# A change to a kernel

A Trainium2 kernel in raw Bass. Each change is traced through the code before it is run; then its result is given, and at the end why.

## The inputs

From the reference program:

~~~python
D_MODEL = 1024
BATCH = 1
SEQ = 1024
DEPTH = 1
HEAD_DIM = 64
DIL_GROUPS = ((128, 1), (512, 4), (2048, 16))
N_DIL_GROUPS = 3
A_HEADS_PER_GROUP = 4
A_HEADS = N_DIL_GROUPS * A_HEADS_PER_GROUP
A_WIDTH = A_HEADS * HEAD_DIM
A_OUT = A_HEADS_PER_GROUP * HEAD_DIM
SB_HEADS = 8
SB_WIDTH = SB_HEADS * HEAD_DIM
BLOCK = 128
ROPE_THETA = 10000.0
MEM_LEN = 256
X_HEADS = 4
X_HEAD_DIM = 128
X_WIDTH = X_HEADS * X_HEAD_DIM
D_FF = ((8 * D_MODEL // 3 + 127) // 128) * 128
CONV_WIDTH = 3
EPS = 1e-6
IN_COLS = 3 * A_WIDTH + 3 * SB_WIDTH + 2 * D_MODEL
CHUNK = 64
N_META = 16
Q_BLOCK = 128
NEG_INF = -1e30
ROPE_BASE = 10000.0
FOX_HEADS = 8
FOX_HEAD_DIM = D_MODEL // (2 * FOX_HEADS)
FOX_WIDTH = FOX_HEADS * FOX_HEAD_DIM
MLA_HEADS = 8
MLA_NOPE_DIM = 64
MLA_ROPE_DIM = 32
MLA_V_DIM = D_MODEL // (2 * MLA_HEADS)
MLA_Q_RANK = D_MODEL // 4
MLA_KV_RANK = D_MODEL // 8
MLA_QK_DIM = MLA_NOPE_DIM + MLA_ROPE_DIM
MLA_WIDTH = MLA_HEADS * MLA_V_DIM
D_IN = sum(IN_SPLITS)
def setup_inputs(seed=0):
    out = dict(first_inputs(seed))
    for name, value in second_inputs(seed + 1).items():
        if name != "x":
            out[name + "_2"] = value
    return out
def setup_inputs(seed=0):
    import zlib
    import numpy as np
    out = dict(_drawn_inputs(seed))
    spreads = {}
    factors = {'ln_mix_g': 3.94,
     'b_gate': 8.0,
     'ln_x_g': 8.0,
     'ln_mem_g': 8.0,
     'q_norm_2': 6.078,
     'kv_norm_2': 3.896,
     'ln_ffn_g': 5.76,
     'conv_b': 6.079}
    for name, (base, spread) in spreads.items():
        noise = np.random.default_rng([zlib.crc32(name.encode()), seed]).standard_normal(out[name].shape)
        drawn = base * np.exp(spread * noise) if base else spread * noise
        out[name] = __import__('jax').numpy.asarray(drawn.astype(out[name].dtype))
    for name, factor in factors.items():
        out[name] = (out[name] * factor).astype(out[name].dtype)
    return out
~~~

## The kernel

This version passes the check below. Parts that the changes do not touch are left out, as marked.

~~~python
from contextlib import ExitStack
import concourse.bass as bass
from concourse import mybir
F32 = mybir.dt.float32
F32R = mybir.dt.float32r
BF16 = mybir.dt.bfloat16
ACT = mybir.ActivationFunctionType
ALU = mybir.AluOpType
AX_X = mybir.AxisListType.X
P = 128
D = 1024
C = D // P
T = 1024
NT = T // P
HALF = 512
MEM = 256
META = 16
# ... lines 18 to 35 left out
class Stage:
    def __init__(self, prev, iters, jobs, units, tiles):
        self.iters, self.jobs, self.units, self.tiles = iters, jobs, units, tiles
        if prev is None:
            self.j0 = self.x0 = self.u0 = self.w0 = 0
        else:
            self.j0 = prev.j0 + prev.iters * len(prev.jobs)
            self.x0 = prev.x0 + prev.iters * prev.jobs.count("x")
            self.u0 = prev.u0 + prev.iters * prev.units
            self.w0 = prev.w0 + prev.iters * prev.tiles
        assert jobs.count("w") == tiles
        if iters > 1:
            assert len(jobs) % 2 == 0 and units % 4 == 0 and tiles % 2 == 0
    def slot(self, k):
        return (self.j0 + k) % 2
    def jobs_before(self, i, k):
        return (self.j0 + k) // 2 + i * (len(self.jobs) // 2)
    def done(self, i, k):
        kind = self.jobs[k]
        if kind == "w":
            return True, self.w0 + i * self.tiles + self.jobs[:k + 1].count("w")
        return False, self.x0 + i * self.jobs.count("x") + self.jobs[:k + 1].count("x")
    def bank(self, u):
        return (self.u0 + u) % 4
    def units_before(self, i, u):
        return (self.u0 + u) // 4 + i * (self.units // 4)
    def unit(self, i, u):
        return self.u0 + i * self.units + u
    def tile(self, i, w):
        return self.w0 + i * self.tiles + w
# ... lines 66 to 74 left out
NUP = 2 * D_FF // P
V_BGATE = 7 * C
V_CONVW = V_BGATE + 2 * C
V_CONVB = V_CONVW + 3 * 2 * D_FF // P
# ... lines 79 to 112 left out
def pair_order():
# ... lines 114 to 116 left out
    first = [[("p1m", h)] + [("p1", h, t, c) for t, c in chunks] for h in range(2)]
# ... lines 118 to 155 left out
def x_order():
# ... lines 157 to 172 left out
            if (h, x) == (0, 1):
                out.append(("mt", 1, unit))
                unit += 1
    out.append(("pv",) + second[-1])
# ... lines 177 to 185 stand in the diff
    st_a.append(Stage(st_a[0], 1, A_JOBS, A_UNITS, 9))
    st_sb = Stage(st_a[1], 2, list("wwwxo") * 2, 48, 6)
# ... lines 188 to 214 stand in the diff
    scratch_c = nc.dram_tensor("decay_rows", (2, 8, T + META), F32, kind="Internal").ap()
    scratch_h = nc.dram_tensor("residual_spill", (P, C * T), F32, kind="Internal").ap()
    with ExitStack() as ctx:
        def sem(name):
            return ctx.enter_context(nc.semaphore(name))
        def sb(name, shape, dt=F32, where=ctx):
            return where.enter_context(nc.sbuf_tensor(name, shape, dt))
        h_at = -(-nc.sbuf_base // 32) * 32
        hT = sb("hT", [P, C, T])
        NH = sb("NH", [P, C, T + META], F32R)
        NL = sb("NL", [P, C, T + META], F32R)
        w_raw = [sb(f"w_raw{s}", [P, 1024]) for s in range(2)]
        WH = [sb(f"w_high{s}", [P, 1024], F32R) for s in range(2)]
        WL = [sb(f"w_low{s}", [P, 1024], F32R) for s in range(2)]
        consts = sb("consts", [P, 2, P])
        ident, ones = consts[:, 0, :], consts[:, 1, :]
# ... lines 231 to 237 left out
        m_mla, m_mlaT = masks[:, 8, :], masks[:, 9, :]
        sel = sb("sel", [P, P], F32R)
        vecs = sb("vecs", [P, V_END])
        eps = sb("eps", [P, 1])
# ... lines 242 to 247 stand in the diff
        neg_tri, neg_ones = sums_w[:, 0, :], sums_w[:, 1, :]
        xkT = sb("xkT", [P, KV_CHUNKS, MEM], F32, first)
        xv = sb("xv", [P, 2, X_WIDTH], F32, first)
        with ExitStack() as s:
            masks_raw = sb("masks_raw", [P, 10 * P], F32, s)
            x_in = [sb(f"x_in{n}", [P, D], F32, s) for n in range(4)]
            memT = sb("memT", [P, C, MEM], F32, s)
            MH = sb("mem_high", [P, C, MEM], F32R, s)
            ML = sb("mem_low", [P, C, MEM], F32R, s)
# ... lines 257 to 285 left out
        with ExitStack() as s:
            YH = sb("y_high", [P, 6, T], F32R, s)
            YL = sb("y_low", [P, 6, T], F32R, s)
            mixH = sb("mix_high", [P, 1, T], F32R, s)
            mixL = sb("mix_low", [P, 1, T], F32R, s)
            sg = [sb(f"gate{n}", [P, T], F32, s) for n in range(2)]
        with ExitStack() as s:
            sq1 = [sb(f"sq_x{n}", [P, T], F32, s) for n in range(2)]
            nrm1 = [sb(f"nrm_x{n}", [P, T], F32, s) for n in range(2)]
            with ExitStack() as s2:
# ... lines 296 to 303 left out
                oH = sb("oH", [P, 2, T], F32R, s2)
                oL = sb("oL", [P, 2, T], F32R, s2)
            with ExitStack() as s2:
                cg = [sb(f"conv_gate{n}", [P, T], F32, s2) for n in range(2)]
                cv = [sb(f"conv_val{n}", [P, T], F32, s2) for n in range(2)]
                aH = sb("act_high", [P, 2, T], F32R, s2)
                aL = sb("act_low", [P, 2, T], F32R, s2)
        first.close()
        with ExitStack() as s:
# ... lines 313 to 324 left out
            uF = vtF = sb("uF", [P, T], F32, s)
            dF = sb("dF", [P, T], F32, s)
# ... lines 327 to 339 left out
        def over_h(name, shape):
            t_ = nc.alloc_sbuf_tensor_at(name, shape, F32R, offset=over[0])
# ... lines 342 to 353 left out
        ps = ctx.enter_context(nc.psum_tensor("ps", [P, 8, HALF], F32))
        pair = [ps[:, 2 * n:2 * n + 2, :].rearrange("p a b -> p (a b)") for n in range(2)]
        bank = [ps[:, 4 + n, :] for n in range(4)]
        c_landed = sem("c_landed")
        c_ready = sem("c_ready")
        x_landed = [sem(f"x_landed{n}") for n in range(4)]
        w_landed = [sem(f"w_landed{n}") for n in range(2)]
        w_high = sem("w_high_ready")
        w_ready = sem("w_ready")
        tile_done = sem("tile_done")
        job_done = sem("job_done")
# ... lines 365 to 370 stand in the diff
        a_q, a_row, a_pv, a_dve, a_y = (
            sem(x) for x in ("a_qk_ready", "a_shift_ready", "a_prob_used", "a_dve_step", "a_y_ready"))
        y_high, y_low, reloaded, g_t, g_h, g_m = (
            sem(x) for x in ("y_high_ready", "y_low_ready", "residual_reloaded", "mix_ready", "mix_high_ready",
                             "mix_low_ready"))
        w_part = sem("w_part_landed")
        x_neg, x_turned, x_pv, x_o, x_oh, x_ol = (
            sem(x) for x in ("x_minus_max_ready", "x_maxT_ready", "x_prob_used", "x_out_ready", "x_out_high_ready", "x_out_low_ready"))
        x_rows = [sem(f"x_rows_landed{h}") for h in range(2)]
        f_c, f_c1, f_act, f_prod, f_hi, f_lo = (
            sem(x) for x in ("conv_started", "conv_tap1", "silu_done", "act_ready", "act_high_ready",
                             "act_low_ready"))
        l_dve, l_act, l_cs, l_hl, l_spill = (
            sem(x) for x in ("decay_dve_step", "decay_act_step", "decay_scanned", "decay_split", "decay_spilled"))
        k_set, kx_in = sem("second_block_set"), [sem(f"key_rows_landed{h}") for h in range(2)]
        p_neg, p_turned, p_pv, p_den, p_u, p_dve, p_o, p_v = (
            sem(x) for x in ("p_minus_max_ready", "p_maxT_ready", "p_prob_used", "p_denominator_ready",
                             "p_numerator_ready", "p_dve_step", "p_out_ready", "p_v_ready"))
        p_exp, p_lo, p_vh, p_vm = (
            sem(x) for x in ("p_exp_done", "p_low_ready", "p_v_high_ready", "p_meta_v_high_ready"))
# ... lines 391 to 396 left out
        o_high, o_low, y_out, n_add = sem("o_high_ready"), sem("o_low_ready"), sem("y_ready"), sem("n_added")
# ... lines 398 to 400 left out
        s_abs, s_e, s_l, s_sp, s_tri, s_acc, s_pv, s_zero = (
            sem(x) for x in ("sb_minus_abs", "sb_exp", "sb_log", "sb_softplus_ready", "sb_sums_done",
                             "sb_carry_ready", "sb_weights_used", "sb_carry_zeroed"))
        s_hi, s_lo, s_qh, s_kh, s_set = (
            sem(x) for x in ("sb_soft_high_ready", "sb_soft_low_ready", "sb_query_high_ready", "sb_key_high_ready",
                             "sb_constants_set"))
        masks_cast = sem("masks_cast")
        def wait_done(eng, st, i, k):
            w, v = st.done(i, k)
            eng.wait_ge(tile_done if w else job_done, v)
        def wait_pair(eng, st, i, k):
            eng.wait_ge(job_free[st.slot(k)], st.jobs_before(i, k))
        def wait_freed(eng, st, i, k):
            eng.wait_ge(job_free[st.slot(k)], st.jobs_before(i, k) + 1)
# ... lines 415 to 417 left out
            eng.wait_ge(unit_free[st.bank(u)], st.units_before(i, u))
        def wait_unit(eng, st, i, u):
            eng.wait_ge(unit_done, st.unit(i, u) + 1)
        hv = hT[:, :, :]
# ... lines 422 to 436 stand in the diff
                   (NH[:, 2:3, 0:T], NL[:, 2:3, 0:T]), ud, ud),
            "kvm": (st_nkvm, lat[:, 2:3, T:T + META], META, vecs[:, V_KVN:V_KVN + 1], 128,
                    (NH[:, 2:3, T:T + META], NL[:, 2:3, T:T + META]), ud, ud),
            "post": (st_npost, yF[:, :, :], T, gain(6), D, "add", [oc(0), oc(1)], [oc(2), oc(3)]),
        }
        UPDATED = {"x": (st_g1, 0, 0), "ffn": (st_x[1], 0, 6), "fin": (st_f1, 0, 0)}
        NORM = {}
        n_calls = n_chunks = n_split = 0
        for name, norm in NORMS.items():
            NORM[name] = (n_calls, n_chunks, n_split)
# ... lines 447 to 452 stand in the diff
            cs, nt, rows = src.shape[1], max(width // P, 1), min(width, P)
            if base:
                act.wait_ge(sq_used, base)
            if sq_ is nrm_:
                act.wait_ge(n_lo, split)
# ... lines 458 to 465 stand in the diff
                nc.scalar.activation(sq_[c % 2][:, 0:width], src[:, c, :], ACT.Square).then_inc(n_sq, 1)
# ... lines 467 to 507 stand in the diff
                                        dst[0][:, c, :].bitcast(F32), ALU.subtract).then_inc(n_lo, 1)
            def add(c):
                dve.wait_ge(n_tmp, base + c + 1)
                nc.vector.tensor_tensor(hT[:, c, :], hT[:, c, :], nrm_[c % 2][:, 0:width], ALU.add).then_inc(n_add, 1)
            if split:
                dve.wait_ge(n_lo, split)
            for c in range(cs):
                if not isinstance(dst, str) and c >= 2:
                    dve.wait_ge(n_lo, split + c - 1)
                if dst == "add" and c >= 2:
# ... lines 518 to 532 stand in the diff
            return nc.tensor.matmul(o, wl, xh, start=False, stop=stop)
        def dense(pe, st, i, k, w, xh, xl, kc=C, width=T, ready=None, at=0, step=P, meta=None, parts=None):
            slot = (st.w0 + w) % 2
            pe.wait_ge(w_ready, st.tile(i, w) + 1)
            wait_pair(pe, st, i, k)
            part = lambda t, c: t[slot][:, at + c * step:at + c * step + P]
            if meta is not None:
                if ready is not None:
                    pe.wait_ge(n_lo, NORM["prem"][2] + C)
                o = meta[0][:, meta[1]:meta[1] + META]
                for c in range(kc):
                    mm = three(o, part(WH, c), part(WL, c), xh[:, c, T:T + META], xl[:, c, T:T + META],
                               c == 0, c == kc - 1)
                if len(meta) > 2:
                    mm.then_inc(meta[2], 1)
            for h0 in range(0, width, HALF):
                n = min(HALF, width - h0)
                for c in range(kc):
                    if ready is not None and h0 == 0:
                        pe.wait_ge(parts or n_lo, ready + c + 1)
# ... lines 553 to 562 stand in the diff
                nc.vector.tensor_tensor(hT[:, f, :], hT[:, f, :], pair[st.slot(k0 + f)], ALU.add)\
                    .then_inc(job_free[st.slot(k0 + f)], 1)
        def load_parts(sp, st, i, w, before, parts):
            slot = (st.w0 + w) % 2
            sp.wait_ge(w_ready, st.tile(i, w) - 1)
            sp.nop(nofuse=True)
            for dst, src in parts[:-1]:
                sp.dma_start(dst(w_raw[slot]), src).then_inc(w_part, 16)
            sp.wait_ge(w_part, (before + len(parts) - 1) * 16)
# ... lines 572 to 574 left out
        def cols(first, n, chunks=1, step=P):
            return lambda t: t[:, 0:chunks * step].rearrange("p (c n) -> p c n", c=chunks)[:, :, first:first + n]
        def load_tile(sp, st, i, w, *parts):
            slot = (st.w0 + w) % 2
            if not (isinstance(i, int) and st.tile(i, w) < 2):
                sp.wait_ge(w_ready, st.tile(i, w) - 1)
                sp.nop(nofuse=True)
            for first, n, src in parts:
                kc = src.shape[1]
# ... lines 584 to 588 left out
        XS, NM, KV, NX, SB = st_load, st_nmem, st_kv, st_nmix, st_sb
        SBU = sb_units()
        sb_first = lambda n: (SBU[n][2] % 4) * P if SBU[n][2] // 4 == SBU[n][1] else 0
        G0, G, G1, F0, FFN, F1, GT, FOX, LAT, MLA, OUT = st_g0, st_g, st_g1, st_f0, st_ffn, st_f1, st_gt, st_fox, st_lat, st_mla, st_out
# ... lines 593 to 605 left out
        def _(sp):
# ... lines 607 to 668 left out
            for k in range(4):
                up_tile(F0, 0, k, 0, k)
            with sp.Fori(0, FFN.iters) as i:
                up_tile(FFN, i, 0, i + 1, 0)
                down_tiles(FFN, i, 1, i)
                for k in range(1, 4):
                    up_tile(FFN, i, 2 + k, i + 1, k)
            down_tiles(F1, 0, 0, FFN.iters)
            with sp.Fori(0, GT.iters) as i:
# ... lines 678 to 684 stand in the diff
                    col = first + pb * P
                    load_tile(sp, FOX, pb // 2, 3 * (pb % 2) + n, (0, P, w_in2[:, :, col:col + P]))
            def maxima_rows(st, pb, rows):
                for h in range(2):
                    unit = [w[-1] for w in PO if w[:2] == ("mt", h)][0]
                    wait_unit_freed(sp, st, (pb % 4) // 2, 58 * (pb % 2) + unit)
                    for row_, part in ((rows[h][0], mtH), (rows[h][1], mtL)):
# ... lines 692 to 733 left out
        def _(pool):
            def split(slot, n):
# ... lines 736 to 774 left out
        def _(act):
# ... lines 776 to 889 left out
            def gates(st, i, k, n, x):
# ... lines 891 to 893 left out
                nc.scalar.activation(sg[x][:, :], pair[st.slot(k)], ACT.Sigmoid,
                                     bias=vecs[:, bass.ds(n + (V_BGATE + x * C), 1)]).then_inc(job_free[st.slot(k)], 1)
# ... lines 896 to 906 left out
            for p in range(2):
                X = st_x[p]
# ... lines 909 to 911 left out
                for what in XO:
                    if what[0] == "mt":
                        _, h, unit = what
# ... lines 915 to 918 left out
                    elif what[0] == "p2":
                        _, h, half, j, n, unit = what
# ... lines 921 to 929 left out
            def activations(st, i, job, n):
                def start(x, v):
# ... lines 932 to 936 left out
                    nc.scalar.activation((cv if v else cg)[x][:, :], pair[st.slot(k)], ACT.Identity,
                                         scale=vecs[:, bass.ds(n * 2 + (V_CONVW + 2 * NUP + ft), 1)],
                                         bias=vecs[:, bass.ds(n * 2 + (V_CONVB + ft), 1)]).then_inc(f_c, 1)
# ... lines 940 to 942 left out
                def high(x):
                    act.wait_ge(f_prod, n * 2 + (x + 1))
                    nc.scalar.activation(aH[:, x, :], cv[x][:, :], ACT.Copy).then_inc(f_hi, 1)
# ... lines 946 to 950 left out
                start(1, 1)
                silu(1)
                high(1)
            activations(F0, 0, lambda k: k, 0)
# ... lines 955 to 963 stand in the diff
                    act.nop(nofuse=True)
                    nc.scalar.activation(oT[:, bass.ds(i + 4 * x, 1), :].rearrange("p a b -> p (a b)"),
                                         pair[GT.slot(x)], ACT.Silu).then_inc(job_free[GT.slot(x)], 1)
            nc.scalar.preload_act_table_set("natural_log_exp_and_others")
# ... lines 968 to 970 left out
            nc.scalar.activation(lx[:, :], lx[:, :], ACT.Ln, bias=1.0).then_inc(l_act, 1)
# ... lines 972 to 981 left out
            def attend_act(st, i, q, pb, scale, k_u):
# ... lines 983 to 990 left out
                for what in PO:
                    if what[0] == "p2":
                        _, h, half, j, n, unit = what
                        b = st.bank(U + unit)
                        c0 = (j % 4) * P if j >= 0 and j // 4 == half else 0
                        rows = META if j < 0 else P
# ... lines 997 to 1007 left out
            with act.Fori(0, FOX.iters) as i:
                for q in range(2):
# ... lines 1010 to 1017 left out
                    for h in range(2):
                        rows = slice(HD * h, HD * h + HD)
# ... lines 1020 to 1070 left out
            with act.Fori(0, OUT.iters) as i:
                for x in range(2):
                    wait_done(act, OUT, i, x)
                    act.nop(nofuse=True)
                    nc.scalar.activation(yF[:, bass.ds(i * 2 + x, 1), :].rearrange("p a b -> p (a b)"),
                                         pair[OUT.slot(x)], ACT.Copy).then_inc(job_free[OUT.slot(x)], 1)
            for x in range(2):
                wait_freed(act, OUT, OUT.iters - 1, x)
            norm_act(act, "post")
            for t in range(NT):
# ... lines 1081 to 1083 left out
                nc.scalar.activation(oc(4 + t % 2), pair[st_st.slot(t)], ACT.Copy).then_inc(out_ready, 1)
                act.wait_ge(out_ready, t + 1)
                nc.scalar.sem_inc(job_free[st_st.slot(t)], 1)
        @block.vector
        def _(dve):
            dve.wait_ge(c_landed, 16 * 4)
            nc.vector.memset(eps[:, :], EPS)
            nc.vector.memset(sel[:, :].bitcast(F32), 0.0)
            for h in range(2):
                nc.vector.memset(shift[h][:, :].bitcast(F32), 0.0)
            nc.vector.tensor_copy(masks[:, :, :].rearrange("p a b -> p (a b)"), masks_raw[:, :]).then_inc(masks_cast, 1)
# ... lines 1095 to 1100 stand in the diff
                nc.vector.sem_inc(free, n)
            norm_dve(dve, "mem")
            norm_dve(dve, "mix")
            step = [0]
            def link(ins):
# ... lines 1106 to 1108 left out
            dve.wait_ge(tile_done, KV.w0 + KV.iters * KV.tiles)
# ... lines 1110 to 1156 left out
            def row(A, p, h):
                dve.wait_ge(a_rows[h], 48 * (p + 1))
                r0, r1, r2 = mrows
# ... lines 1160 to 1297 left out
            for p in range(2):
# ... lines 1299 to 1313 left out
                for what in XO:
                    if what[0] == "p1":
                        _, h, u, unit = what
# ... lines 1317 to 1323 left out
                    elif what[0] == "mt":
                        _, h, unit = what
# ... lines 1326 to 1337 left out
            def taps(st, i, job, n, x, v):
# ... lines 1339 to 1343 left out
                w0 = vecs[:, bass.ds(n * 2 + (V_CONVW + ft), 1)]
# ... lines 1345 to 1349 left out
            def products(st, i, job, n):
                def product(x):
                    dve.wait_ge(f_act, n * 2 + (x + 1))
                    wait_freed(dve, st, i, job(2 * x + 1))
                    nc.vector.tensor_tensor(cv[x][:, :], cv[x][:, :], cg[x][:, :], ALU.mult).then_inc(f_prod, 1)
                def low(x):
                    dve.wait_ge(f_hi, n * 2 + (x + 1))
                    dve.wait_ge(f_prod, n * 2 + (x + 1))
                    nc.vector.tensor_tensor(aL[:, x, :], cv[x][:, :], aH[:, x, :].bitcast(F32), ALU.subtract)\
                        .then_inc(f_lo, 1)
# ... lines 1360 to 1365 left out
                low(1)
            taps(F0, 0, lambda k: k, 0, 0, 0)
            products(F0, 0, lambda k: k, 0)
            with dve.Fori(0, FFN.iters) as i:
                taps(FFN, i, f_job, i + 1, 0, 0)
                add_update(dve, FFN, i, 1)
                products(FFN, i, f_job, i + 1)
            add_update(dve, F1, 0, 0)
# ... lines 1374 to 1381 stand in the diff
            for src, dst in ((bank[LG.bank(0)][0:8, 0:META], lz[:, 0:META]), (pair[LG.slot(0)][0:8, :], lz[:, META:])):
                if src.shape[1] == META:
                    wait_unit(dve, LG, 0, 0)
                else:
                    wait_done(dve, LG, 0, 0)
                r = nc.vector.tensor_scalar(dst, src, vecs[0:8, V_BF:V_BF + 1], -1.0, ALU.add, ALU.mult)
                r.then_inc(unit_free[LG.bank(0)] if src.shape[1] == META else job_free[LG.slot(0)], 1)
            wait_freed(dve, LG, 0, 0)
            nc.vector.sem_inc(l_dve, 1)
            nc.vector.scalar_tensor_tensor(lx[:, :], lz[:, :], -1.0, lz[:, :], ALU.mult, ALU.min).then_inc(l_dve, 1)
            dve.wait_ge(l_act, 2)
            nc.vector.scalar_tensor_tensor(lz[:, :], lz[:, :], 0.0, lx[:, :], ALU.max, ALU.add).then_inc(l_cs, 1)
            dve.wait_ge(l_cs, 1)
            nc.vector.tensor_tensor_scan(lcs[:, :], one_row[:, :], lz[:, :], 0.0, ALU.mult, ALU.add).then_inc(l_cs, 1)
# ... lines 1396 to 1598 left out
        def _(pe):
            pe.wait_ge(c_landed, 16 * 4)
            pe.wait_ge(c_ready, 1)
            for k in range(11):
# ... lines 1603 to 1605 left out
                for c in range(C):
                    t_ = nc.tensor.transpose(pair[XS.slot(k)][:, c * r:(c + 1) * r], x_in[k % 4][0:r, c * P:(c + 1) * P],
                                             ident[0:r, 0:r])
                t_.then_inc(job_done, 1)
            norm_pe(pe, "mem")
            with pe.Fori(0, KV.iters) as i:
                dense(pe, KV, i, 0, 0, MH, ML, width=MEM, ready=NORM["mem"][2])
                pe.wait_ge(w_ready, KV.tile(i, 1) + 1)
                wait_pair(pe, KV, i, 1)
                s_ = (KV.w0 + 1) % 2
                for t in range(2):
                    for c in range(C):
                        o = pair[KV.slot(1)][:, t * P:(t + 1) * P]
                        xh, xl = MH[:, c, t * P:(t + 1) * P], ML[:, c, t * P:(t + 1) * P]
                        nc.tensor.matmul(o, xh, WH[s_][:, c * P:(c + 1) * P], start=(c == 0), stop=False)
                        nc.tensor.matmul(o, xl, WH[s_][:, c * P:(c + 1) * P], start=False, stop=False)
                        mm = nc.tensor.matmul(o, xh, WL[s_][:, c * P:(c + 1) * P], start=False, stop=(c == C - 1))
                mm.then_inc(tile_done, 1)
            norm_pe(pe, "mix")
# ... lines 1625 to 1631 stand in the diff
                    for t in range(NT):
                        mm = nc.tensor.transpose(pair[A.slot(k)][:, t * P:(t + 1) * P], vtmp[:, t * P:(t + 1) * P], ident)
                    mm.then_inc(job_done, 1)
                for k, (kind, n) in enumerate((("w", 0), ("w", 1), ("w", 2), ("w", 3), ("t", 0), ("w", 4), ("w", 5),
                                               ("w", 6), ("t", 1), ("w", 7), ("w", 8))):
                    proj(k, n) if kind == "w" else turn_values(k, n)
                for what in a_order():
                    if what[0] == "p1":
                        _, h, g, u, unit = what
# ... lines 1641 to 1658 left out
                    elif what[0] == "mt":
                        _, h, unit = what
# ... lines 1661 to 1663 left out
                    elif what[0] == "p2":
                        _, h, g, u, unit = what
# ... lines 1666 to 1686 left out
                    elif what[0] == "pv":
                        _, h, g, u, n, unit = what
# ... lines 1689 to 1709 left out
            with pe.Fori(0, SB.iters) as i:
                for q in range(2):
# ... lines 1712 to 1715 left out
                    def scores(n):
# ... lines 1717 to 1724 left out
                        mm = nc.tensor.matmul(o[:, c0:HALF], sKH[:, ks], sQL[h][:, qs], start=False, stop=not diag,
                                              skip_group_check=True)
                        if diag:
                            mm = nc.tensor.matmul(o[:, c0:c0 + P], identb, m_sb, start=False, stop=True,
                                                  skip_group_check=True)
                        mm.then_inc(unit_done, 1)
                    def sums(n):
# ... lines 1732 to 1735 left out
                        nc.tensor.matmul(o[:, c0:HALF], triR[:, :], spH[n % 3][:, c0:HALF], start=False, stop=False,
                                         skip_group_check=True)
# ... lines 1738 to 1777 left out
            dense(pe, G0, 0, 0, 0, NH, NL)
            dense(pe, G0, 0, 1, 1, NH, NL)
            pe.wait_ge(y_low, 6)
            branches(G0, 0, 2, 2)
            with pe.Fori(0, G.iters) as i:
                dense(pe, G, i, 0, 0, NH, NL)
                pe.wait_ge(g_m, i + 2)
                update(pe, G, i, 1, 1, mixH, mixL, 1)
# ... lines 1786 to 1797 stand in the diff
                        wait_freed(pe, X, 0, h)
                        wait_bank(pe, X, 0, unit)
                        for x in range(2):
                            t = 2 * u + x
                            mm = nc.tensor.matmul(bank[X.bank(unit)][:, x * MEM:(x + 1) * MEM],
                                                  qX[h][:, t * P:(t + 1) * P], xkT[:, 2 * p + h, :], start=True, stop=True)
                        mm.then_inc(unit_done, 1)
                    elif what[0] == "mt":
                        _, h, unit = what
                        pe.wait_ge(x_neg, 2 * p + h + 1)
                        wait_bank(pe, X, 0, unit)
                        nc.tensor.transpose(bank[X.bank(unit)][0:NT, 0:P], mXn[h][:, :], ident).then_inc(unit_done, 1)
                    elif what[0] == "p2":
                        _, h, half, j, n, unit = what
                        pe.wait_ge(x_rows[h], 32 * (p + 1))
                        wait_bank(pe, X, 0, unit)
# ... lines 1814 to 1816 left out
                    elif what[0] == "pv":
                        _, h, half, j, n, unit = what
                        ku = 2 + 2 * h
                        if n % 4 == 0:
                            wait_pair(pe, X, 0, ku)
                            wait_pair(pe, X, 0, ku + 1)
                        wait_unit_freed(pe, X, 0, unit)
                        hs = slice(half * HALF, (half + 1) * HALF)
                        nc.tensor.matmul(pair[X.slot(ku)][:, hs], xv[:, j, (2 * p + h) * P:(2 * p + h + 1) * P],
                                         pX[n % 2][:, :], start=(j == 0), stop=(j == 1))
# ... lines 1827 to 1836 stand in the diff
                update(pe, FFN, i, 1, 1, aH, aL, 2)
# ... lines 1838 to 1850 stand in the diff
            def attend_pe(st, i, q, pb, first_pass, second_pass, m_q, m_k, k_v, k_u, ready):
                U = 58 * q
                def passes(o, parts, more):
                    for n, (l, r) in enumerate(parts):
                        mm = nc.tensor.matmul(o, l, r, start=(n == 0), stop=(n == len(parts) - 1 and not more))
                    return mm
                for what in PO:
# ... lines 1858 to 1861 left out
                    if what[0] == "vtm":
                        wait_unit_freed(pe, st, i, U)
                        wait_bank(pe, st, i, U + 1)
                        nc.tensor.transpose(b[0:META, 0:P], vtm[:, :], ident).then_inc(unit_done, 1)
# ... lines 1866 to 1885 left out
                    elif what[0] == "p2":
                        _, h, half, j, n, unit = what
# ... lines 1888 to 1891 left out
                        ks, rows = (slice(T, T + META), META) if j < 0 else (slice(j * P, (j + 1) * P), P)
# ... lines 1893 to 1897 left out
                    elif what[0] == "pv":
                        _, h, half, j, n = what
# ... lines 1900 to 1907 left out
                        rows, t = (META, NT) if j < 0 else (P, j)
# ... lines 1909 to 1918 left out
            with pe.Fori(0, FOX.iters) as i:
                for q in range(2):
# ... lines 1921 to 1927 left out
                    def ready(h):
# ... lines 1929 to 1942 left out
            with pe.Fori(0, MLA.iters) as i:
                for q in range(2):
# ... lines 1945 to 1955 left out
                    def ready(h):
                        pe.wait_ge(m_qk, pm * 2 + (h + 1))
                        wait_unit_freed(pe, MLA, i, U)
                    attend_pe(MLA, i, q, pb,
                              lambda h, qs, ks: ((qMh[h][:, qs], kMh[h][:, ks]),
                                                 (qMl[h][0:ROWS, qs], kMh[h][0:ROWS, ks]),
                                                 (qMh[h][:, qs], kMl[h][:, ks])),
# ... lines 1963 to 1971 stand in the diff
                wait_pair(pe, st_st, 0, t)
                for c in range(C):
                    mm = nc.tensor.transpose(pair[st_st.slot(t)][:, c * P:(c + 1) * P], hT[:, c, t * P:(t + 1) * P], ident)
                mm.then_inc(job_done, 1)
# ... lines 1976 to 1995 left out
        np.eye(P, dtype=np.float32),
# ... lines 1997 to 2027 left out
~~~

## The check

Each version is built for the chip and then run in the instruction-level simulator with its race detector on. The run must end, and the outputs must be finite and agree with the reference within bounds. A version can fail by a data race, a semaphore race, a deadlock, NaN or inf, wrong values, a read of memory that it has not written, or a refusal by the build. The simulator fills memory that was never written with NaN and refuses most reads of bytes that still belong to an earlier tile.

## Change 1, to the kernel above

~~~diff
--- before.py
+++ after.py
@@ -177,9 +177,9 @@
     return out
 def program(nc, a, out):
     st_load = Stage(None, 1, ["x"] * 11, 0, 0)
-    st_nmem = Stage(st_load, 1, ["o", "x"], 0, 0)
+    st_nmem = Stage(st_load, 1, [], 0, 0)
     st_kv = Stage(st_nmem, 4, ["w", "w"], 0, 2)
-    st_nmix = Stage(st_kv, 1, ["o", "x"], 0, 0)
+    st_nmix = Stage(st_kv, 1, [], 0, 0)
     A_JOBS = list("wwwwxwwwxwwx") + ["o"] * 6
     A_UNITS = 10 + 10 + 2 + 20
     st_a = [Stage(st_nmix, 1, A_JOBS, A_UNITS, 9)]
@@ -188,27 +188,26 @@
     st_g0 = Stage(st_sb, 1, list("wwxw"), 0, 3)
     st_g = Stage(st_g0, 7, list("w") + list("xxxxxxxw") + list("wxw"), 0, 4)
     st_g1 = Stage(st_g, 1, list("xxxxxxxw"), 0, 1)
-    st_nx = Stage(st_g1, 1, ["o", "x"], 0, 0)
+    st_nx = Stage(st_g1, 1, [], 0, 0)
     X_JOBS = list("wwoooo") + list("xxxw") * 2
     st_x = [Stage(st_nx, 1, X_JOBS, 18, 4)]
     st_x.append(Stage(st_x[0], 1, X_JOBS, 18, 4))
-    st_nf = Stage(st_x[1], 1, ["o", "x"], 0, 0)
+    st_nf = Stage(st_x[1], 1, [], 0, 0)
     st_f0 = Stage(st_nf, 1, list("wwww"), 0, 4)
     st_ffn = Stage(st_f0, D_FF // 256 - 1, list("w") + list("xxxw") * 2 + list("www"), 0, 6)
     st_f1 = Stage(st_ffn, 1, list("xxxw") * 2, 0, 2)
-    st_nfin = Stage(st_f1, 1, ["o", "x"], 0, 0)
-    st_npre = Stage(st_nfin, 1, ["o", "x"], 0, 0)
-    st_nprem = Stage(st_npre, 1, ["o", "x"], 0, 0)
+    st_nfin = Stage(st_f1, 1, [], 0, 0)
+    st_nprem = Stage(st_nfin, 1, [], 0, 0)
     st_gt = Stage(st_nprem, 4, ["w", "w"], 0, 2)
     st_log = Stage(st_gt, 1, ["w"], 1, 1)
     st_fox = Stage(st_log, 2, list("wwwxoo") * 2, 116, 6)
     st_lat = Stage(st_fox, 1, list("wwww"), 2, 4)
-    st_nq = Stage(st_lat, 1, ["o", "x"], 0, 0)
-    st_nkv = Stage(st_nq, 1, ["o", "x"], 0, 0)
-    st_nkvm = Stage(st_nkv, 1, ["o", "x"], 0, 0)
+    st_nq = Stage(st_lat, 1, [], 0, 0)
+    st_nkv = Stage(st_nq, 1, [], 0, 0)
+    st_nkvm = Stage(st_nkv, 1, [], 0, 0)
     st_mla = Stage(st_nkvm, 2, list("xwxwxoo") * 2, 116, 4)
     st_out = Stage(st_mla, 4, ["w", "w"], 0, 2)
-    st_npost = Stage(st_out, 1, ["o", "x"], 0, 0)
+    st_npost = Stage(st_out, 1, [], 0, 0)
     st_st = Stage(st_npost, 1, ["x"] * 8, 0, 0)
     last = st_st
     NTILES = last.w0 + last.iters * last.tiles
@@ -242,6 +241,9 @@
         std = sb("std", [P, NT])
         rstd = sb("rstd", [P, NT])
         metaT = sb("metaT", [P, C, META])
+        gain2 = sb("gain_product", [P, C])
+        gain_sq = sb("one_gain_square", [P, C, 2])
+        fin_t = sb("norm_scalars", [P, 5, NT])
         first = ExitStack()
         shift = [sb(f"shift{h}", [P, T], F32R, first) for h in range(2)]
         sums_w = sb("sums_w", [P, 2, P], F32, first)
@@ -365,6 +367,8 @@
         job_free = [sem(f"job_free{n}") for n in range(2)]
         unit_done = sem("unit_done")
         unit_free = [sem(f"unit_free{n}") for n in range(4)]
+        n_row, n_var, n_fin, n_keep = (
+            sem(x) for x in ("n_rstd_row_ready", "n_second_variance", "n_fin_step", "n_kept"))
         n_sq, sq_used, n_std, n_rs, n_tmp, n_hi, n_lo = (
             sem(x) for x in ("n_square", "n_square_used", "n_std", "n_rstd", "n_scaled", "n_high", "n_low"))
         spilled = sem("residual_spilled")
@@ -422,15 +426,15 @@
         gain = lambda n: vecs[:, n * C:(n + 1) * C]
         oc = lambda n: oT[:, n, :]
         ud = [uF[:, :], dF[:, :]]
+        sq_m, nrm_m = ([t_[:, n * META:(n + 1) * META] for n in range(2)] for t_ in (uF, dF))
         NORMS = {
             "mem": (st_nmem, memT[:, :, :], MEM, gain(2), D, (MH[:, :, :], ML[:, :, :]), sq, nrm),
             "mix": (st_nmix, hv, T, gain(0), D, (NH[:, :, 0:T], NL[:, :, 0:T]), sq, nrm),
             "x": (st_nx, hv, T, gain(1), D, (NH[:, :, 0:T], NL[:, :, 0:T]), sq1, nrm1),
             "ffn": (st_nf, hv, T, gain(3), D, (NH[:, :, 0:T], NL[:, :, 0:T]), sq1, nrm1),
-            "fin": (st_nfin, hv, T, gain(4), D, "keep", sq1, nrm1),
-            "pre": (st_npre, hv, T, gain(5), D, (NH[:, :, 0:T], NL[:, :, 0:T]), [oc(0), oc(1)], [oc(2), oc(3)]),
+            "fin": (st_nfin, hv, T, gain2, D, (NH[:, :, 0:T], NL[:, :, 0:T]), sq1, nrm1),
             "prem": (st_nprem, metaT[:, :, :], META, gain(5), D,
-                     (NH[:, :, T:T + META], NL[:, :, T:T + META]), [oc(0), oc(1)], [oc(2), oc(3)]),
+                     (NH[:, :, T:T + META], NL[:, :, T:T + META]), sq_m, nrm_m),
             "q": (st_nq, lat[:, 0:2, 0:T], T, vecs[:, V_QN:V_QN + 2], 256,
                   (NH[:, 0:2, 0:T], NL[:, 0:2, 0:T]), ud, ud),
             "kv": (st_nkv, lat[:, 2:3, 0:T], T, vecs[:, V_KVN:V_KVN + 1], 128,
@@ -447,6 +451,10 @@
             n_calls, n_chunks = n_calls + 1, n_chunks + norm[1].shape[1]
             if not isinstance(norm[5], str):
                 n_split += norm[1].shape[1]
+        norm_sum = bank[0]
+        norm_row = ps[:, 6:8, :].rearrange("p a b -> p (a b)")
+        keep_row = ps[:, 4:6, :].rearrange("p a b -> p (a b)")
+        ROWS_READY = {name: NORM[name][0] + 1 + (NORM[name][0] > NORM["fin"][0]) for name in NORMS}
         def norm_act(act, name):
             st, src, width, _, d, dst, sq_, nrm_ = NORMS[name]
             call, base, split = NORM[name]
@@ -458,8 +466,6 @@
             for c in range(cs):
                 if c >= 2:
                     act.wait_ge(sq_used, base + c - 1)
-                if name == "pre":
-                    act.wait_ge(n_tmp, NORM["fin"][1] + c + 1)
                 if name in UPDATED:
                     u_st, u_i, u_k = UPDATED[name]
                     wait_freed(act, u_st, u_i, u_k + c)
@@ -467,41 +473,64 @@
             act.wait_ge(sq_used, base + cs)
             if call:
                 act.wait_ge(n_rs, call)
-            nc.scalar.activation(std[0:rows, 0:nt], pair[st.slot(0)][0:rows, 0:2 * nt:2], ACT.Sqrt,
+            nc.scalar.activation(std[0:rows, 0:nt], norm_sum[0:rows, 0:2 * nt:2], ACT.Sqrt,
                                  scale=1.0 / d, bias=eps[0:rows, :]).then_inc(n_std, 1)
-            act.wait_ge(n_std, call + 1)
-            nc.scalar.sem_inc(job_free[st.slot(0)], 1)
+            if name == "fin":
+                act.wait_ge(n_var, 1)
+                nc.scalar.activation(fin_t[:, 3, :], fin_t[:, 2, :], ACT.Sqrt, scale=1.0 / d, bias=eps[:, :])\
+                    .then_inc(n_var, 1)
             if not isinstance(dst, str):
                 for c in range(cs):
                     act.wait_ge(n_tmp, base + c + 1)
                     nc.scalar.activation(dst[0][:, c, :], nrm_[c % 2][:, 0:width], ACT.Copy).then_inc(n_hi, 1)
-        def norm_pe(pe, name):
+        def norm_sums(pe, name, c):
             st, src, width, _, d, dst, sq_, nrm_ = NORMS[name]
             call, base, split = NORM[name]
             cs, nt, rows = src.shape[1], max(width // P, 1), min(width, P)
-            wait_pair(pe, st, 0, 0)
-            for c in range(cs):
-                pe.wait_ge(n_sq, base + c + 1)
+            pe.wait_ge(n_sq, base + c + 1)
+            for t in range(nt):
+                mm = nc.tensor.matmul(norm_sum[0:rows, 2 * t:2 * t + 2], sq_[c % 2][:, t * rows:(t + 1) * rows],
+                                      gain_sq[:, c, :] if name == "fin" else ones[:, 0:2],
+                                      start=(c == 0 and t == 0), stop=(c == cs - 1), skip_group_check=True)
+            mm.then_inc(sq_used, 1)
+        def norm_pe(pe, name, first=0):
+            st, src, width, _, d, dst, sq_, nrm_ = NORMS[name]
+            call, base, split = NORM[name]
+            cs, nt, rows = src.shape[1], max(width // P, 1), min(width, P)
+            for c in range(first, cs):
+                norm_sums(pe, name, c)
+            pe.wait_ge(n_rs, call + 1)
+            if base:
+                pe.wait_ge(n_tmp, base)
+            def broadcast(to, scalars):
                 for t in range(nt):
-                    mm = nc.tensor.matmul(pair[st.slot(0)][0:rows, 2 * t:2 * t + 2],
-                                          sq_[c % 2][:, t * rows:(t + 1) * rows], ones[:, 0:2],
-                                          start=(c == 0 and t == 0), stop=(c == cs - 1), skip_group_check=True)
-                mm.then_inc(sq_used, 1)
-            pe.wait_ge(n_rs, call + 1)
-            wait_pair(pe, st, 0, 1)
-            for t in range(nt):
-                mm = nc.tensor.matmul(pair[st.slot(1)][:, t * rows:(t + 1) * rows],
-                                      rstd[0:rows, t:t + 1].broadcast_to([rows, P]), ident[0:rows, 0:rows],
-                                      start=True, stop=True)
-            mm.then_inc(job_done, 1)
+                    mm = nc.tensor.matmul(to[:, t * rows:(t + 1) * rows],
+                                          scalars[0:rows, t:t + 1].broadcast_to([rows, P]), ident[0:rows, 0:rows],
+                                          start=True, stop=True)
+                mm.then_inc(n_row, 1)
+            broadcast(norm_row, rstd)
+            if name == "fin":
+                broadcast(keep_row, fin_t[:, 0, :])
         def norm_dve(dve, name):
             st, src, width, g_, d, dst, sq_, nrm_ = NORMS[name]
             call, base, split = NORM[name]
             cs, nt, rows = src.shape[1], max(width // P, 1), min(width, P)
-            wait_freed(dve, st, 0, 0)
-            nc.vector.reciprocal(rstd[0:rows, 0:nt], std[0:rows, 0:nt]).then_inc(n_rs, 1)
-            wait_done(dve, st, 0, 1)
-            R = pair[st.slot(1)][:, 0:width]
+            dve.wait_ge(n_std, call + 1)
+            if name == "fin":
+                r1, r1sq, var, std2, r2 = (fin_t[:, n, :] for n in range(5))
+                nc.vector.reciprocal(r1, std[:, :]).then_inc(n_fin, 1)
+                dve.wait_ge(n_fin, 2)
+                nc.vector.tensor_tensor(r1sq, r1, r1, ALU.mult).then_inc(n_fin, 1)
+                dve.wait_ge(n_fin, 3)
+                nc.vector.tensor_tensor(var, norm_sum[:, 1:2 * NT:2], r1sq, ALU.mult).then_inc(n_var, 1)
+                dve.wait_ge(n_var, 2)
+                nc.vector.reciprocal(r2, std2).then_inc(n_fin, 1)
+                dve.wait_ge(n_fin, 4)
+                nc.vector.tensor_tensor(rstd[:, :], r1, r2, ALU.mult).then_inc(n_rs, 1)
+            else:
+                nc.vector.reciprocal(rstd[0:rows, 0:nt], std[0:rows, 0:nt]).then_inc(n_rs, 1)
+            dve.wait_ge(n_row, ROWS_READY[name])
+            R = norm_row[:, 0:width]
             def low(c):
                 dve.wait_ge(n_hi, split + c + 1)
                 nc.vector.tensor_tensor(dst[1][:, c, :], nrm_[c % 2][:, 0:width],
@@ -518,15 +547,17 @@
                     dve.wait_ge(n_add, c - 1)
                 if dst == "add" and c == 0:
                     dve.wait_ge(reloaded, 32)
-                to = src[:, c, :] if dst == "keep" else nrm_[c % 2][:, 0:width]
-                nc.vector.scalar_tensor_tensor(to, src[:, c, :], g_[:, c:c + 1], R, ALU.mult, ALU.mult)\
-                    .then_inc(n_tmp, 1)
-                if c >= 1 and dst != "keep":
+                nc.vector.scalar_tensor_tensor(nrm_[c % 2][:, 0:width], src[:, c, :], g_[:, c:c + 1], R,
+                                               ALU.mult, ALU.mult).then_inc(n_tmp, 1)
+                if c >= 1:
                     add(c - 1) if dst == "add" else low(c - 1)
-            dve.wait_ge(n_tmp, base + cs)
-            nc.vector.sem_inc(job_free[st.slot(1)], 1)
-            if dst != "keep":
-                add(cs - 1) if dst == "add" else low(cs - 1)
+            add(cs - 1) if dst == "add" else low(cs - 1)
+        def keep(dve):
+            dve.wait_ge(n_row, ROWS_READY["fin"] + 1)
+            dve.wait_ge(n_tmp, NORM["fin"][1] + C)
+            for c in range(C):
+                nc.vector.scalar_tensor_tensor(hT[:, c, :], hT[:, c, :], gain(4)[:, c:c + 1], keep_row,
+                                               ALU.mult, ALU.mult).then_inc(n_keep, 1)
         def three(o, wh, wl, xh, xl, start, stop):
             nc.tensor.matmul(o, wh, xh, start=start, stop=False)
             nc.tensor.matmul(o, wh, xl, start=False, stop=False)
@@ -553,10 +584,25 @@
                     mm = three(pair[st.slot(k)][:, h0:h0 + n], part(WH, c), part(WL, c),
                                xh[:, c, h0:h0 + n], xl[:, c, h0:h0 + n], c == 0, c == kc - 1)
             return mm.then_inc(tile_done if st.jobs[k] == "w" else job_done, 1)
-        def update(pe, st, i, k0, w0, xh, xl, kc):
+        def dense2(pe, st, i, k, w, ready, parts=None):
+            for x in range(2):
+                pe.wait_ge(w_ready, st.tile(i, w + x) + 1)
+                wait_pair(pe, st, i, k + x)
+            for c in range(C):
+                pe.wait_ge(parts or n_lo, ready + c + 1)
+                for x in range(2):
+                    slot, cs = (st.w0 + w + x) % 2, slice(c * P, (c + 1) * P)
+                    for h0 in (0, HALF):
+                        mm = three(pair[st.slot(k + x)][:, h0:h0 + HALF], WH[slot][:, cs], WL[slot][:, cs],
+                                   NH[:, c, h0:h0 + HALF], NL[:, c, h0:h0 + HALF], c == 0, c == C - 1)
+                    if c == C - 1:
+                        mm.then_inc(tile_done, 1)
+        def update(pe, st, i, k0, w0, xh, xl, kc, norm=None):
             per = C // kc
             for f in range(C):
                 dense(pe, st, i, k0 + f, w0 + f // per, xh, xl, kc=kc, at=(f % per) * P, step=per * P)
+                if norm and f >= 2:
+                    norm_sums(pe, norm, f - 2)
         def add_update(dve, st, i, k0):
             for f in range(C):
                 wait_done(dve, st, i, k0 + f)
@@ -678,7 +724,7 @@
                 load_tile(sp, GT, i, 0, (0, P, w_in2[:, :, bass.ds(i * P + FGATE, P)]))
                 load_tile(sp, GT, i, 1, (0, P, w_in2[:, :, bass.ds(i * P + MGATE, P)]))
             load_parts(sp, st_log, 0, 0, C, [(cols(0, 8, C), w_in2[:, :, FLOG:FLOG + 8])])
-            sp.wait_ge(n_tmp, NORM["fin"][1] + C)
+            sp.wait_ge(n_keep, C)
             sp.dma_start(scratch_h, hT[:, :, :].rearrange("p a b -> p (a b)")).then_inc(spilled, 16)
             def fox_tiles(pb):
                 for n, first in enumerate((FQ, FK, FV)):
@@ -955,9 +1001,8 @@
             with act.Fori(0, FFN.iters) as i:
                 activations(FFN, i, f_job, i + 1)
             norm_act(act, "fin")
-            norm_act(act, "pre")
             norm_act(act, "prem")
-            act.wait_ge(n_lo, NORM["prem"][2] + C)
+            act.wait_ge(n_lo, NORM["prem"][2])
             with act.Fori(0, GT.iters) as i:
                 for x in range(2):
                     wait_done(act, GT, i, x)
@@ -1095,6 +1140,10 @@
             dve.wait_ge(masks_cast, 1)
             nc.vector.memset(sel[0:1, :].bitcast(F32), 1.0)
             nc.vector.memset(sel[HD:HD + 1, :].bitcast(F32), 1.0).then_inc(c_ready, 1)
+            nc.vector.tensor_tensor(gain2[:, :], gain(4), gain(5), ALU.mult)
+            nc.vector.memset(gain_sq[:, :, 0:1], 1.0)
+            nc.vector.tensor_tensor(gain_sq[:, :, 1:2].rearrange("p a b -> p (a b)"), gain(4), gain(4), ALU.mult)\
+                .then_inc(n_fin, 1)
             for free in (s_abs, s_e, s_l, s_sp, s_tri, s_acc, s_pv, s_hi, s_lo):
                 nc.vector.sem_inc(free, 4)
             for free, n in ((g_m, 1), (f_lo, 2), (p_pv, 4), (p_lo, 2), (p_o, 1)):
@@ -1374,8 +1423,7 @@
             for k in range(6, 8):
                 wait_freed(dve, F1, 0, k)
             norm_dve(dve, "fin")
-            dve.wait_ge(n_tmp, NORM["fin"][1] + C)
-            norm_dve(dve, "pre")
+            keep(dve)
             norm_dve(dve, "prem")
             LG = st_log
             nc.vector.memset(one_row[:, :], 1.0).then_inc(l_dve, 1)
@@ -1625,7 +1673,10 @@
             for p in range(2):
                 A = st_a[p]
                 def proj(k, w):
-                    dense(pe, A, 0, k, w, NH, NL, ready=NORM["mix"][2])
+                    if p or k > 1:
+                        dense(pe, A, 0, k, w, NH, NL)
+                    elif k == 0:
+                        dense2(pe, A, 0, 0, 0, NORM["mix"][2])
                 def turn_values(k, g):
                     wait_freed(pe, A, 0, (2, 6, 10)[g])
                     wait_pair(pe, A, 0, k)
@@ -1786,12 +1837,15 @@
                 dense(pe, G, i, 9, 2, NH, NL)
                 branches(G, i, 10, 3)
             pe.wait_ge(g_m, G.iters + 2)
-            update(pe, G1, 0, 0, 0, mixH, mixL, 1)
-            norm_pe(pe, "x")
+            update(pe, G1, 0, 0, 0, mixH, mixL, 1, "x")
+            norm_pe(pe, "x", 6)
             for p in range(2):
                 X = st_x[p]
-                for h in range(2):
-                    dense(pe, X, 0, h, h, NH, NL, ready=NORM["x"][2])
+                if p == 0:
+                    dense2(pe, X, 0, 0, 0, NORM["x"][2])
+                else:
+                    for h in range(2):
+                        dense(pe, X, 0, h, h, NH, NL)
                 for what in XO:
                     if what[0] == "p1":
                         _, h, u, unit = what
@@ -1827,10 +1881,11 @@
                         nc.tensor.matmul(pair[X.slot(ku + 1)][:, hs], ones, pX[n % 2][:, :], start=(j == 0),
                                          stop=(j == 1)).then_inc(x_pv, 1)
                 pe.wait_ge(x_ol, 2 * p + 2)
-                update(pe, X, 0, 6, 2, oH, oL, 2)
-            norm_pe(pe, "ffn")
-            for k in range(4):
-                dense(pe, F0, 0, k, k, NH, NL, ready=NORM["ffn"][2])
+                update(pe, X, 0, 6, 2, oH, oL, 2, "ffn" if p else None)
+            norm_pe(pe, "ffn", 6)
+            dense2(pe, F0, 0, 0, 0, NORM["ffn"][2])
+            for k in range(2, 4):
+                dense(pe, F0, 0, k, k, NH, NL)
             with pe.Fori(0, FFN.iters) as i:
                 dense(pe, FFN, i, 0, 0, NH, NL)
                 pe.wait_ge(f_lo, i * 2 + 4)
@@ -1838,13 +1893,14 @@
                 for k in range(1, 4):
                     dense(pe, FFN, i, 8 + k, 2 + k, NH, NL)
             pe.wait_ge(f_lo, FFN.iters * 2 + 4)
-            update(pe, F1, 0, 0, 0, aH, aL, 2)
-            norm_pe(pe, "fin")
-            norm_pe(pe, "pre")
+            update(pe, F1, 0, 0, 0, aH, aL, 2, "fin")
+            norm_pe(pe, "fin", 6)
+            dense2(pe, GT, 0, 0, 0, NORM["fin"][2])
+            pe.wait_ge(n_keep, C)
             norm_pe(pe, "prem")
-            with pe.Fori(0, GT.iters) as i:
+            with pe.Fori(1, GT.iters) as i:
                 for x in range(2):
-                    dense(pe, GT, i, x, x, NH, NL, ready=NORM["pre"][2])
+                    dense(pe, GT, i, x, x, NH, NL)
             pe.wait_ge(n_lo, NORM["prem"][2] + C)
             wait_bank(pe, st_log, 0, 0)
             dense(pe, st_log, 0, 0, 0, NH, NL, meta=(bank[st_log.bank(0)], 0, unit_done))
@@ -1963,9 +2019,10 @@
                               lambda h, ks, qs: ((kMh[h][:, ks], qMh[h][:, qs]), (kMh[h][:, ks], qMl[h][:, qs]),
                                                  (kMl[h][:, ks], qMh[h][:, qs])),
                               m_mla, m_mlaT, J + 4, J + 5, ready)
-            with pe.Fori(0, OUT.iters) as i:
+            dense2(pe, OUT, 0, 0, 0, 0, parts=o_low)
+            with pe.Fori(1, OUT.iters) as i:
                 for x in range(2):
-                    dense(pe, OUT, i, x, x, NH, NL, ready=0, parts=o_low)
+                    dense(pe, OUT, i, x, x, NH, NL)
             norm_pe(pe, "post")
             pe.wait_ge(n_add, C)
             for t in range(NT):
~~~

### Trace

1. The diff, in order.
- Stage list: eight norm stages lose jobs `["o","x"]`, and `st_npre` goes. This touches job numbering.
- SBUF: `gain2`, `gain_sq` and `fin_t` are added.
- Semaphores: `n_row`, `n_var`, `n_fin`, `n_keep` are added.
- `NORMS`: "fin" writes NH/NL with `gain2`, "pre" is gone, "prem" uses slices of `uF`/`dF`.
- PSUM: `norm_sum` is ps bank 4, `norm_row` is banks 6-7, `keep_row` is banks 4-5.
- `norm_act`, `norm_pe`, `norm_dve` are rewritten; `norm_sums` and `keep` are new.
- `dense2` is new; `update` gains `norm`.
- The spill waits on `n_keep`; the ACT gate wait becomes `NORM["prem"][2]`.
- Vector setup makes the gain products.
- PE call sites use `dense2`, and loops start at 1 for GT and OUT.

2. Job numbering. Each removed list held two jobs, one of them "x", so every later `j0` drops by an even number and slot parity stays. `jobs_before` and `x0` drop consistently because both sides compute them from the same Stage. The iterated stages' assertions concern their own lists, which are unchanged. The numbering closes.

3. Does a norm write bank 4, 6 or 7 while a unit reader is still there? Units: A 84, SB 96, x 36, so `st_log` starts at 216 (bank index 0), FOX at 217, LAT at 449, MLA at 451.
- "mem" and "mix" precede all units.
- "x" sums run inside G1's `update`, long after `pe.wait_ge(y_low, 6)`.
- "ffn" sums run after `pe.wait_ge(x_ol, 2 * p + 2)` with p=1, which follows every X unit.
- LAT's two units sit in bank indices 1 and 2, so the second is ps 6, which is also `norm_row`. Its evacuation is in lines left out. The row write waits `n_rs`, which follows ACT's Sqrt and DVE's reciprocal, so anything earlier on either engine is behind it.

No conflict appears in the printed lines.

4. The reverse: can a unit overwrite a row still being read? After "mix", "x", "ffn" and "fin", `dense2` waits `n_lo` up to `ready + 8`. The last `low` needs `n_hi`, which needs the last `n_tmp`, the row's last reader. A following norm also has `pe.wait_ge(n_tmp, base)`. For "prem", `pe.wait_ge(n_lo, NORM["prem"][2] + C)` precedes the log tile in bank 4. After "kvm", the MLA wait is in omitted lines.

5. `n_row` counts. Calls: mem 0, mix 1, x 2, ffn 3, fin 4, prem 5. "fin" waits 5, `keep` waits 6, and "prem" waits 5+1+1 = 7. "fin" posts two increments (5 and 6), "prem" posts the seventh, and "q" (call 6) needs 8. All increments come from TensorE. The counts agree.

6. The two-scalar chain in "fin". Setup leaves `n_fin` at 1; reciprocal makes 2, the square 3, `r2` 4, with waits at 2, 3 and 4. `n_var`: DVE posts 1, ACT waits 1 and posts 2, DVE waits 2. Each value has one possible source. The variance product reads `norm_sum[:, 1:2*NT:2]` in bank 4 only after `n_std`, so ACT's read of that bank has finished; the second Sqrt reads SBUF. It takes one PSUM input and one SBUF input, which the Trainium skill allows on VectorE. `keep_row` overwrites bank 4 only after `n_rs`, which follows that product.

7. Values. Column 2t sums h², column 2t+1 sums h²·g4². The second variance is r1²·Σh²g4²/d, which is the mean square of the first norm's output. NH receives h·g4·g5·r1·r2, and hT receives h·g4·r1 through `keep`. These are the former results algebraically.

8. `gain_sq`/`gain2` writers: DVE writes them after `c_landed`, with an increment on the last write. TensorE reads `gain_sq` in "fin" after `n_sq`, and ACT reached that through DVE's `job_free` from `add_update`. `gain2` is read by DVE after its own later `n_fin` waits. Written before read.

9. `keep` versus readers of hT. It waits `n_tmp` at base + C, so the "fin" reads are over, and ACT's squares ended before `n_std`. The spill waits `n_keep >= C`. "prem" sums in bank 4 follow `pe.wait_ge(n_keep, C)`, so `keep_row` is not overwritten early.

10. `norm_sums` inside `update`: after f=2, c=0; after f=7, c=5; then `norm_pe(..., 6)` does 6 and 7. ACT's square c waits only for chunk c's add, and chunk f-2's add needs only job f-2, already issued. `sq_used` for c-2 comes earlier on TensorE. Progress holds. The `start` at c=0, t=0 clears bank 4's bits, and `dense` writes the pair banks 0-3, so the interleaved groups do not meet.

11. `dense2`: for c 0..7 it walks both tiles and both halves, four distinct banks, `start` at c=0 and `tile_done` at c=7 in tile order. For A at p=0, k=0 covers jobs 0 and 1 and k=1 does nothing. GT and OUT do iteration 0 outside and run 1..3 inside. Does GT cycle? `dense2` fills both pairs, then "prem" uses only banks 4 and 6; ACT finishes "prem", then frees the pairs by Silu. SP loads GT tiles before its `n_keep` wait. No cycle.

12. "prem" on ACT: Square writes `uF[:, 0:32]` once `sq_used` reaches its base. `sq_ is nrm_` is false, so `n_lo` is not awaited. Could uF lie over `nrm_x1`, which DVE's last `low` still reads? `first` holds 8+1+4+4 = 17 KiB, sq1 takes 17-25 and nrm1[1] takes 29-33 KiB above it. uF follows lines 313 to 324, left out, so its offset cannot be formed. The next sweep over that reused memory, the Silu writes to `oT`, does wait `n_lo` at `NORM["prem"][2]`, which covers the last "fin" low. dF is written by DVE, behind its own lows. This remains open but not shown to fail.

13. `norm_act` lost its `n_std` self-wait and `sem_inc`; DVE now waits `n_std, call + 1` directly, and the next Sqrt waits `n_rs, call`. In `norm_dve` the removed `n_tmp` wait guarded only a `job_free` increment; `low` still waits `n_hi` and `add` waits `n_tmp`. The added SBUF is 32+64+160 bytes, small.

14. Weighing: banks, counts, values and progress all close in the printed lines. The riskiest new access is `keep_row` over bank 4, closed by the `n_rs` wait before it and the `n_keep` wait after it. The residual doubt is the address of `uF`, which would give a data race if it lay over `nrm_x1`. The forecast is that the version passes.

Verdict before the run: it passes the check (chance of passing: 75 in 100).

### Result

The version passed the check. It also gave the right result on a Trainium2 chip.

## Why change 1 passed

A near version failed with a data race:

~~~text
PsumBankConflict: PSUM bank conflict (core 0): PE WRITE(ps) and the earlier DVE READ(ps) both use PSUM bank 4, partitions 0-31, and nothing orders them: the earlier instruction is DVE instruction #997 and engine PE is only synchronized with DVE instructions through #989.
[cut]
~~~

From that version to this one:

~~~diff
--- before.py
+++ after.py
@@ -1897,9 +1897,9 @@
             norm_pe(pe, "fin", 6)
             dense2(pe, GT, 0, 0, 0, NORM["fin"][2])
+            pe.wait_ge(n_keep, C)
             norm_pe(pe, "prem")
             with pe.Fori(1, GT.iters) as i:
                 for x in range(2):
                     dense(pe, GT, i, x, x, NH, NL)
-            pe.wait_ge(n_keep, C)
             pe.wait_ge(n_lo, NORM["prem"][2] + C)
             wait_bank(pe, st_log, 0, 0)
~~~

The place that could most easily break is PSUM bank 4. `keep_row = ps[:, 4:6, :]` and `norm_sum = bank[0]` share it. In "fin", TensorE broadcasts `fin_t[:, 0, :]` into `keep_row`, and `keep(dve)` reads that row eight times, each read posting `n_keep`. The next TensorE writer of bank 4 is "prem", whose `norm_sums` writes `norm_sum`.

Here `pe.wait_ge(n_keep, C)` stands before `norm_pe(pe, "prem")`, so all eight reads have completed first. The "prem" sums otherwise wait on `n_sq`, which ACT posts from `metaT`; those squares are held by nothing that follows `keep`.

The near version had the same wait after the GT loop. Its message reports a PE write and an unordered DVE read on bank 4, with PE synchronized only through an earlier DVE instruction. It does not name the lines, but the two versions differ only in where this wait stands. Between its two places only the "prem" sums write bank 4, and `n_keep` counts only the `keep` reads, so those are the pair. The deciding rule is the message's, and the Trainium skill agrees: two engines on one bank and quadrant at once collide, and software must order them.

Entry to bank 4 is guarded too: the `keep_row` write follows `n_rs`, after both reads of `norm_sum`.

The trace in hindsight. The forecast was right. Step 9 decided it: it quoted `pe.wait_ge(n_keep, C)` and said `keep_row` is not overwritten early; steps 6 and 14 closed the entry side through `n_rs`. Recounted: "prem" is call 5, so its `n_row` wait is 5+1+1 = 7, and `keep` waits 6, as step 5 states.

Step 1 is false where it says that eight norm stages lose their jobs: the diff empties the job lists of ten, and `st_npre` goes besides. Step 2's argument does not depend on that number. Step 4 holds for "prem", though it names only bank 4: its row lies in bank 6, and the same `n_lo` wait stands in the TensorE stream before every later unit.

Step 3 rested on left-out LAT lines, step 4 on the omitted MLA wait, and step 12 on the unprinted offset of `uF`. The pass settles those three doubts for the simulator's race detector.

To carry over. When a change gives one PSUM bank a second use, check that the wait for the last reader of the first use stands before the next TensorE write to that bank, not merely somewhere later in the TensorE stream.
